# A change to a kernel

A Trainium2 kernel in raw Bass. Each change is traced through the code before it is run; then its result is given, and at the end why.

## The inputs

From the reference program:

~~~python
D_MODEL = 1024
BATCH = 1
SEQ = 512
DEPTH = 2
GRID_W = 64
CTX_LEN = 256
N_EVEN = (DEPTH + 1) // 2
N_ODD = DEPTH // 2
N_MOD = 6
ATT_WIDTH = D_MODEL // 2
HY_WIDTH = D_MODEL - ATT_WIDTH
ATT_V_DIM = 128
ATT_HEADS = ATT_WIDTH // ATT_V_DIM
ATT_QK_DIM = ATT_V_DIM // 2
Q_COLS = ATT_HEADS * 2 * ATT_QK_DIM
K_COLS = ATT_HEADS * 2 * ATT_QK_DIM
V_COLS = ATT_HEADS * ATT_V_DIM
KV_START = Q_COLS
HY_START = Q_COLS + K_COLS + V_COLS
HY_COLS = 3 * HY_WIDTH
IN_COLS = HY_START + HY_COLS
Q_BLOCK = 128
ROPE_BASE = 10000.0
HY_POS_EMB = 33
HY_FILTER_HIDDEN = 64
HY_SHORT_CONV = 3
HY_DECAY_TARGET = 1e-2
HY_FAST_DECAY_PCT = 0.3
HY_SLOW_DECAY_PCT = 1.5
HY_FILTER_STD = 0.005
POOL_WINDOWS = (2, 4, 8, 16)
POOL_GROUPS = len(POOL_WINDOWS)
POOL_GROUP_DIM = D_MODEL // POOL_GROUPS
D_FF = 4 * D_MODEL
NORM_EPS = 1e-6
SUBLN_EPS = 1e-5
LRU_WIDTH = D_MODEL
LRU_BLOCKS = 8
LRU_BLOCK_W = LRU_WIDTH // LRU_BLOCKS
CONV_W = 4
LRU_C = 8.0
MLA_HEADS = 8
QK_NOPE = 128
QK_ROPE = 64
def setup_inputs(seed=0):
    out = dict(first_inputs(seed))
    for name, value in second_inputs(seed + 1).items():
        if name != "x":
            out[name + "_2"] = value
    return out
def setup_inputs(seed=0):
    import zlib
    import numpy as np
    out = dict(_drawn_inputs(seed))
    spreads = {}
    factors = {'norm1_g': 3.292,
     'mix_b_out': 6.543,
     'lam_q1': 7.462,
     'lam_k1': 3.005,
     'lam_q2': 8.0,
     'lam_k2': 6.724,
     'subln_g': 5.003,
     'hy_conv_b': 8.0,
     'hy_pos_b1': 8.0,
     'hy_freq1': 8.0,
     'hy_pos_b2': 7.807,
     'hy_freq2': 8.0,
     'pool_scale': 4.847,
     'conv_b_2': 4.994,
     'lru_ba_2': 47.095,
     'lru_bx_2': 21.934,
     'q_norm_g_2': 8.0,
     'kv_norm_g_2': 8.0,
     'final_norm_g_2': 26.456}
    for name, (base, spread) in spreads.items():
        noise = np.random.default_rng([zlib.crc32(name.encode()), seed]).standard_normal(out[name].shape)
        drawn = base * np.exp(spread * noise) if base else spread * noise
        out[name] = jnp.asarray(drawn.astype(out[name].dtype))
    for name, factor in factors.items():
        out[name] = (out[name] * factor).astype(out[name].dtype)
    return out
~~~

## The kernel

This version passes the check below. Parts that the changes do not touch are left out, as marked.

~~~python
import math
import numpy as np
import concourse.bass as bass
from concourse import mybir
D, T, C = 1024, 512, 256
P = 128
KD = D // P
FF = 4 * D
F2 = -(-8 * D // (3 * 256)) * 256
SLOT = 2048
RING = 3
ADA_COLS = 384
ADA_N = 6 * D // ADA_COLS
ADA_DEEP = 4
CTX_ADA_N = -(-2 * D // ADA_COLS)
MODS_N = 6 * D // P
LATE_AT = CTX_ADA_N * ADA_COLS // P
LATE_N = MODS_N - LATE_AT
# ... lines 19 to 53 left out
class Stage:
    def __init__(self, index, name, slots, kt, mt):
# ... lines 56 to 60 left out
        self.ada = {}
def make_stages():
# ... lines 63 to 71 left out
    columns = [(0, LATE_AT + n, n) for n in range(LATE_N)]
    late = [(i, s) for i in range(4) for s in range(stages[i].slots)]
    for (i, s), count in zip(late, (1, 1, 3, 3, 5, 5, 3, 3, 3, 2, 1)):
        stages[i].ada[s] = columns[:count]
        del columns[:count]
    assert not columns
    for n, first in enumerate((5, 9, 18)):
        section = [(st, s) for st in stages[first:first + 4] for s in range(st.slots)][1:-1]
        for i, (st, s) in enumerate(section):
            at, to = (MODS_N * j // len(section) for j in (i, i + 1))
            st.ada[s] = [(n + 1, m, LATE_N + n * MODS_N + m) for m in range(at, to)]
# ... lines 83 to 90 left out
        self.sem = ctx.enter_context(nc.semaphore(name))
        self.step, self.raised, self.seen = step, 0, {}
    def next(self, me, n=1):
# ... lines 94 to 99 left out
    def count(self, ins, sig):
        sig.raised += 1
        self.last = (sig, sig.raised)
        return ins
# ... lines 104 to 106 left out
def build(nc, a, out):
# ... lines 108 to 112 left out
    with ctx:
# ... lines 114 to 138 left out
        ring_f = place("ring_f32", [P, RING, 4, T], at=wh_at)
# ... lines 140 to 142 left out
        big = place("big", [P, 32, T])
        ada_at = cursor[0]
        ada_w = place("ada_w", [P, 2, D])
        cond_row = place("cond_row", [P, D])
# ... lines 147 to 163 left out
        gainc = place("gain_ctx", [P, 8])
        decay4 = place("lru_decay", [P, 16])
        cols = place("cols", [P, 32])
        sp = place("softplus", [P, 3, 16])
        shift_acc = place("shift_acc", [P, 2 * P])
        shift_out = place("shift_out", [P, 2])
        warm = place("warm", [P, 1])
        eps12 = place("eps12", [P, 1])
        eps_ones = place("eps_ones", [P, P])
        hid_h = place("hidden_hi", [P, 16, T], f32r, at=big_at)
        hid_l = place("hidden_lo", [P, 16, T], f32r, at=big_at + 4 * 16 * T)
        ch = place("ctx_hi", [P, KD, C], f32r, at=small_at)
        cz = place("ctx_mod", [P, KD, C], at=small_at + 4 * KD * C)
        cl = place("ctx_lo", [P, KD, C], f32r, at=small_at + 4 * KD * C)
        lamp, eps6, eps5, lame, neglam, postg = (cols[:, 0:2], cols[:, 2:3], cols[:, 3:4], cols[:, 4:6],
                                                 cols[:, 6:7], cols[:, 7:8])
        fb = cols[:, 8:10]
        sums, rsum = cols[:, 16:20], cols[:, 20:24]
        negmax = cols[:, 12:16]
        q_bias = cols[:, 24:28]
        ps = ctx.enter_context(nc.psum_tensor("psum", [P, 8, T], f32))
        def B(i, n=T):
            return ps[:, i, 0:n]
        def V(name, j=0, n=1, p=P):
            return vec[0:p, VEC[name][0] + j:VEC[name][0] + j + n]
        signals = {}
        def S(name, step=1):
            if name not in signals:
                signals[name] = Signal(nc, ctx, name, step)
            return signals[name]
        def L(name):
            return S(name, 16)
        w_loaded = [L("w_loaded%d" % r) for r in range(RING)]
        w_hi_ready, w_split = S("w_hi_ready"), S("w_split")
        slots = [(st, s) for st in stages for s in range(st.slots)]
        taken, hid_hi_ready = S("taken"), S("hid_hi_ready")
        slot_done = S("slot_done")
# ... lines 201 to 207 stand in the diff
        ada_used, ada_cols, ada_read = S("ada_used"), S("ada_cols"), S("ada_read")
        mixed, mlp1, mlp2 = stages[0:5], stages[5:9], stages[9:13]
        apart = (0, 1, mixed[4].slot0, mixed[4].slot0 + 1)
        hybrid = [stages[13:22], stages[22:31]]
        sites = [Site(n, *x) for n, x in enumerate((
            (mlp1[0], (0, 24), True), (mlp2[0], (1, 24), False),
            (hybrid[0][0], (0, 0), False), (hybrid[0][5], (0, 24), True),
            (hybrid[1][0], (1, 0), False), (hybrid[1][5], (1, 24), True)))]
        site_of = {x.g0: x for x in sites}
        merged = sites[2]
        x_used, scaled = S("x_used"), S("scaled")
        part_squared, part_hi = S("part_squared"), S("part_hi")
        sum_added = S("sum_added")
        alone_h, alone_l = hid_h[:, 8:16, :], hid_l[:, 8:16, :]
        def unscaled(site):
            return (alone_h, alone_l) if site.apart else (xh, xl)
        first_sum, first_root = staging[:, 0, :], small[:, 4, :]
        engines = {n: Engine(nc, ctx, n) for n in ("sync", "scalar", "tensor", "vector", "gpsimd")}
        KT1 = big[:, 4:10, :].rearrange("p a t -> p (a t)").rearrange("p (h n) -> p h n", h=HEADS1)
        def four(x):
            return x.rearrange("p a t -> p (a t)").rearrange("p (t n) -> p t n", t=4)
        QK2 = ([small[:, 0, :], small[:, 1, :], small[:, 2, :], small[:, 3, :], rstd[:]],
               [big[:, 19 + n, :] for n in range(5)])
        V2 = (four(staging), four(big[:, 28:30, :]))
        first_norms = {T: (t1[:], rstd[:]), C: (big[:, 31, 0:C], staging[:, 0, 0:C])}
        tanh_of = (big[:, 28, :], staging[:, 0, :])
        latent2 = staging[:, 1, :]
        exp_rows = (big[:, 30, :], big[:, 31, :], sq[:, 0, :])
        steps2 = 4 * HEADS2
        w_q = extra[:, 4:6, :].rearrange("p a t -> p (a t)")[:, 0:768].rearrange("p (k n) -> p k n", k=2)
        w_k, w_v = extra[:, 5, 256:512], shift_acc[:, :]
        ahead = {2: (0, 1), 3: (2, 3), 4: (4, 5), 5: (6, 7), 6: (8,)}
        LRU_W = small[:, 0:4, :].rearrange("p a t -> p (a t)").rearrange("p (g n) -> p g n", g=16)
        steps1 = [(hd, q) for hd in range(HEADS1) for q in range(T // P)]
        def rows1(n):
            e = big[:, 24:27, :] if n % 2 == 0 else extra[:, 0:3, :]
            return e.rearrange("p a t -> p (a t)")[:, 0:KEYS1]
        other1 = extra[:, 3:6, :].rearrange("p a t -> p (a t)")[:, 0:KEYS1]
        ring_in = [raw[:, r, :].rearrange("p (a t) -> p a t", a=4) for r in range(RING)]
        decay, dft_in, dft_back = ring_in
        u_cols, u_spec = ring_f[:, 0], (ring_f[:, 1], ring_f[:, 2])
        taps_diff = xz[:, 4:8, :]
# ... lines 250 to 263 stand in the diff
            return uses1[2 * n:2 * n + 2] if 2 * n < len(uses1) else (None, None)
        for n, (hd, q) in enumerate(steps1):
            for name in (*fill_of(n), ("osum", hd - 1) if hd and q == 1 else None):
                if name:
                    fill_at[name] = len(fill_at) + 1
        fill_at["osum", HEADS1 - 1] = len(fill_at) + 1
        pads = small[:, 0:5, :].rearrange("p a t -> p (a t)")[:, 0:4 * (T + 2 * PAD)].rearrange("p (b n) -> p b n", b=4)
        block = ctx.enter_context(nc.Block())
        @block.sync
        def _(eng):
            me = engines["sync"]
            me.e = eng
            def load(dst, src, sig):
                me.count(eng.dma_start(dst, src).then_inc(L(sig).sem, 16), L(sig))
            def load_first_ada(n):
                b = n % ADA_DEEP
                if n >= ADA_DEEP:
                    eng.wait_ge(ada_cols.sem, n - ADA_DEEP + 1)
                for half in range(2):
                    eng.dma_start(first_w[:, b, half, :], a["ada_first"][2 * n + half]).then_inc(first_loaded[b].sem, 16)
            def load_slot(st, s):
                g = st.slot0 + s
                if g >= RING:
                    eng.wait_ge(slot_done.sem, g - RING + 1)
                eng.dma_start(raw[:, g % RING, 0:st.floats], a["w%d" % st.index][s]).then_inc(w_loaded[g % RING].sem, 16)
            def load_stage(st, first=0):
                for s in range(first, st.slots):
                    load_slot(st, s)
            load(vec[:], a["vec"], "vec_loaded")
            load_first_ada(0)
            for half in range(2):
                k4 = slice(4 * half, 4 * half + 4)
                load(h[:, k4, :], a["xT"].rearrange("(k p) t -> p k t", p=P)[:, k4, :], "x_loaded%d" % half)
            load(big[:, 0:4, :].rearrange("p a (b t) -> p (a b) t", t=C),
                 a["ctxT"].rearrange("(k p) t -> p k t", p=P), "ctx_loaded")
            for n in range(1, ADA_DEEP):
                load_first_ada(n)
# ... lines 301 to 306 left out
            load(cond_row[:], a["c_row"], "row_loaded")
# ... lines 308 to 332 left out
            load(cond_row[:], a["c_row"], "row_loaded")
# ... lines 334 to 344 left out
            eng.wait_ge(ada_read.sem, LATE_N + MODS_N)
            load(cond_row[:], a["c2_row"], "row_loaded")
            load(big[:, 8:12, :], a["pool_inv"].rearrange("g p t -> p g t"), "pool_loaded")
            load(big[:, 12:16, :], a["pool_w"].rearrange("p (a n) -> p a n", a=4), "pool_loaded")
            for st in mlp2:
                load_stage(st, 2 if st is mlp2[0] else 0)
            for l in range(2):
                load_slot(hybrid[l][0], 0)
                load_slot(hybrid[l][0], 1)
                load_slot(hybrid[l][0], 2)
                load(small[:, 0:4, :], a["lru_w"][l].rearrange("p (a n) -> p a n", a=4), "lru_loaded")
                for st in hybrid[l][:4]:
                    load_stage(st, 3 if st is hybrid[l][0] else 0)
                load_slot(hybrid[l][4], 0)
                load_slot(hybrid[l][4], 1)
                for pair in range(HEADS2 // 2):
                    if pair:
                        eng.wait_ge(S("proj_out").sem, 9 * (4 * l + pair))
                    load(w_q, a["w_uq"][l, pair].rearrange("k p n -> p k n"), "proj_loaded")
                    load(w_k, a["w_ukv"][l, pair, :, 0:256], "proj_loaded")
                    load(w_v, a["w_ukv"][l, pair, :, 256:512], "proj_loaded")
                load_stage(hybrid[l][4], 2)
                if l == 0:
                    eng.wait_ge(S("values2").sem, HEADS2)
                    load(cond_row[:], a["c2_row"], "row_loaded")
                for st in hybrid[l][5:]:
                    load_stage(st)
            for k in range(KD):
                eng.wait_ge(S("out_ready").sem, k + 1)
                load(out[k * P:(k + 1) * P, :], h[:, k, :], "stored")
            eng.wait_ge(L("stored").sem, 16 * (KD))
        @block.gpsimd
        def _(eng):
            me = engines["gpsimd"]
            me.e = eng
            g = nc.gpsimd
            def load_columns(stages):
                for st in stages:
                    for s in range(st.slots):
                        for layer, m, n in st.ada.get(s, ()):
                            if n in (0, LATE_N):
# ... lines 386 to 394 stand in the diff
                odd = odd_parts["u", part, f]
                me.count(g.tensor_tensor(plus, minus, odd, ALU.add).then_inc(me.done.sem, 1), me.done)
                eng.wait_ge(*me.own())
# ... lines 398 to 405 stand in the diff
        def _(eng):
            me = engines["tensor"]
            me.e = eng
            mm = nc.tensor.matmul
            def banks_free(g):
                st, s = slots[g]
                if g in site_of:
                    eng.wait_ge(scaled.sem, 2 * site_of[g].index + 2)
                elif st.takes:
                    eng.wait_ge(taken.sem, st.taken0 + (s + 1) * st.takes)
                else:
                    eng.wait_ge(evacuated.sem, st.evac0 + (s + 1) * st.outs)
            def three(o, w_h, w_l, x_h, x_l, first, last):
                mm(o, w_h, x_h, start=first, stop=False)
                mm(o, w_h, x_l, start=False, stop=False)
                return mm(o, w_l, x_h, start=False, stop=last)
            def slot(st, s, x_h, x_l, wait_k=None, x_read=None, order=None):
                g = st.slot0 + s
                r, b = g % 2, g % RING
                eng.wait_ge(w_split.sem, g + 1)
                if g >= 2:
                    banks_free(g - 2)
                if st.name == "v":
                    for o in range(KEYS1 // P):
                        dst = ps[:, 2 * r + (0, 1, 4)[o // 2], (o % 2) * 256:(o % 2) * 256 + 256]
                        for k in range(st.kt):
                            w = slice(k * 256, k * 256 + 256)
                            t = slice(o * P, o * P + P) if o < 4 else slice((o - 4) * P, (o - 3) * P)
                            t_h, t_l = (x_h[:, k, t], x_l[:, k, t]) if o < 4 else (ch[:, k, t], cl[:, k, t])
                            ins = three(dst, t_h, t_l, wh[:, b, w], wl[:, b, w], k == 0, k == st.kt - 1)
                else:
                    order = order or range(st.kt)
                    for k in order:
                        if wait_k:
                            wait_k(k)
                        for m in range(st.mt):
                            w = slice((k * st.mt + m) * P, (k * st.mt + m + 1) * P)
# ... lines 443 to 524 left out
            eng.wait_ge(L("ident_loaded").sem, L("ident_loaded").next(me))
# ... lines 526 to 544 left out
            def filter_layer(n):
                fill_free()
                if n == 0:
                    eng.wait_ge(L("filter_loaded").sem, L("filter_loaded").next(me, 4))
# ... lines 549 to 551 left out
                else:
                    eng.wait_ge(S("sines").sem, 1)
                    for r in range(2):
                        rows = slice(64 * r, 64 * r + 64)
                        ins = mm(ps[rows, 7, 0:256], small[rows, 6, 64:128], hidden1[rows, :],
                                 start=True, stop=True, tile_position=(64 * r, 64 * r))
                filled(ins)
            def taps(t, half):
                fill_free()
                if t == 0 and half == 0:
                    eng.wait_ge(L("filter_w_loaded").sem, L("filter_w_loaded").next(me, 2))
                    eng.wait_ge(S("sines").sem, 2)
                rows = slice(64 * (t // 2), 64 * (t // 2) + 64)
                filled(mm(B(7), hidden2[rows, t % 2 * P:(t % 2 + 1) * P], filter_w[rows, half, :], start=True, stop=True))
            def spectrum(of, part, f, odd):
                fill_free()
                if of == "u":
                    if (part, f, odd) == (0, 0, 0):
                        eng.wait_ge(L("dft_loaded").sem, L("dft_loaded").next(me))
                    src = u_cols
                else:
                    eng.wait_ge(S("taps_used").sem, 4)
                    src = taps_diff if part else taps_sum
                at = 256 * part + f * P
                for t in (2 * odd, 2 * odd + 1):
                    ins = mm(B(7), dft_in[:, t, at:at + P], src[:, t, :], start=t % 2 == 0, stop=t % 2 == 1)
                filled(ins)
            def fill(use):
                if use is None:
                    return
                if use[0] == "angle":
# ... lines 583 to 587 left out
            def back(j):
                if j == 0:
                    eng.wait_ge(S("product_ready").sem, 2)
                    eng.wait_ge(L("dft_back_loaded").sem, L("dft_back_loaded").next(me))
                    eng.wait_ge(S("exp1").sem, 2 * len(steps1))
                    eng.wait_ge(S("turned1").sem, len(steps1))
                for odd in range(2):
                    at = slice(256 * odd, 256 * odd + 256)
                    for i in range(4):
                        f, part = i // 2, i % 2
                        ins = mm(ps[:, 2 + j, at], k_spec[part][2 * f + odd][:, j * P:(j + 1) * P], dft_back[:, i, at],
# ... lines 599 to 633 left out
            eng.wait_ge(L("pool_loaded").sem, L("pool_loaded").next(me, 2))
# ... lines 635 to 644 left out
            for l in range(2):
                products(hybrid[l][0], xh, xl)
                eng.wait_ge(L("lru_loaded").sem, L("lru_loaded").next(me))
# ... lines 648 to 665 left out
                def proj2(pair, o):
                    if o == 0:
                        eng.wait_ge(L("proj_loaded").sem, L("proj_loaded").next(me, 3))
# ... lines 669 to 729 left out
        def _(eng):
# ... lines 731 to 733 left out
            def first_squares(tiles, n, at, loaded):
                for k, x in enumerate(tiles):
                    if k in loaded:
                        eng.wait_ge(L(loaded[k]).sem, 16)
# ... lines 738 to 753 left out
            def row_sigmoid(n):
                eng.wait_ge(L("row_loaded").sem, 16 * n)
                act(ada_w[:, 0, :], cond_row[:], ACT.Sigmoid).then_inc(S("row_sigmoid").sem, 1)
# ... lines 757 to 825 left out
            def angle_sine(st, s):
                if st is mlp1[1] and s in (2, 4):
                    eng.wait_ge(S("angles2").sem, S("angles2").next(me))
                    at = small[:, 5 if s == 2 else 6, :]
                    me.count(act(at, at, ACT.Sin).then_inc(S("sines2").sem, 1), S("sines2"))
# ... lines 831 to 863 left out
            eng.wait_ge(L("vec_loaded").sem, L("vec_loaded").next(me))
# ... lines 865 to 895 left out
            stage(mixed[2], lambda s, o, r, dst: act(
                dst[:, 0:256], ps[:, 2 * r + (0, 1, 4)[o // 2], (o % 2) * 256:(o % 2) * 256 + 256], ACT.Copy))
            def hyena_in(s, o, r, dst):
                j = 2 * s + o
                act(big[:, 16 + j if j < 8 else 20 + j, :], B(2 * r + o), ident_f, bias=conv_b1[:, j:j + 1], scale=V("conv_w1", j))
                return act(dst, B(2 * r + o), ident_f, bias=V("mix_b_in", 12 + j))
            stage(mixed[3], hyena_in)
            def exps1(n, use=None):
                for c in range(2):
                    if c == 1:
                        fill(use)
                    eng.wait_ge(S("negmax1").sem, S("negmax1").next(me))
                    if c == 0:
                        eng.wait_ge(S("turns1").sem, max(0, n - 1))
                        dst = rows1(n)
                    else:
                        eng.wait_ge(S("weights1").sem, max(0, n))
                        dst = other1
                    me.count(act(dst, ps[:, 2 * c:2 * c + 2, :].rearrange("p a t -> p (a t)")[:, 0:KEYS1],
                                         ACT.Exp, bias=negmax[:, 2 * (n % 2) + c:2 * (n % 2) + c + 1],
                                         accum_out=sums[:, 2 * (n % 2) + c:2 * (n % 2) + c + 1]).then_inc(S("exp1").sem, 1), S("exp1"))
                    eng.wait_ge(*me.own())
            def osq1(hd):
                eng.wait_ge(S("values1").sem, hd + 1)
                me.count(act(sq[:, 0, :], B(6), ACT.Square).then_inc(S("osq1").sem, 1), S("osq1"))
                eng.wait_ge(*me.own())
            def oroot1(hd):
                eng.wait_ge(S("fill_out").sem, fill_at["osum", hd])
                eng.wait_ge(S("root_used").sem, S("root_ready").raised)
                me.count(act(rstd[:], B(7), ACT.Ln, bias=eps5, scale=1.0 / P).then_inc(S("fill_read").sem, 1), S("fill_read"))
                eng.wait_ge(S("fill_read").sem, fill_at["osum", hd])
                me.count(act(rstd[:], rstd[:], ACT.Exp, scale=-0.5).then_inc(S("root_ready").sem, 1), S("root_ready"))
                eng.wait_ge(*me.own())
            def fill(use):
                if use is None or use[0] in ("angle", "tap"):
                    return
                eng.wait_ge(S("fill_out").sem, fill_at[use])
# ... lines 933 to 951 stand in the diff
                act(u_cols[:, :, j * P:(j + 1) * P], B(4 + j).rearrange("p (t n) -> p t n", n=P), ACT.Copy).then_inc(S("u_turned").sem, 1)
            for n, (hd, q) in enumerate(steps1):
                if n + 1 < len(steps1):
                    exps1(n + 1, fill_of(n)[0])
                eng.wait_ge(S("turns1").sem, n + 1)
                if q == 0:
                    eng.wait_ge(S("values1").sem, max(0, hd))
                me.count(act(small[:, 0:6, q * P:(q + 1) * P],
                                        ps[:, 4:6, :].rearrange("p a t -> p (a t)")[:, 0:KEYS1].rearrange("p (j t) -> p j t", t=P),
                                        ACT.Copy).then_inc(S("turned1").sem, 1), S("turned1"))
                eng.wait_ge(*me.own())
                if hd and q == 0:
                    osq1(hd - 1)
                fill(fill_of(n)[1])
                if n in (0, 2):
                    sine(n // 2)
                if hd and q == 1:
                    oroot1(hd - 1)
                if n == len(steps1) - 2:
                    eng.wait_ge(S("filter_sums").sem, 4)
                    split_hi(mixed[4].slot0)
            osq1(HEADS1 - 1)
            oroot1(HEADS1 - 1)
            eng.wait_ge(S("product_ready").sem, 2)
            split_hi(mixed[4].slot0 + 1)
            bias_out = V("mix_b_out", 0, 8)
            row_sigmoid(2)
            ready_root()
            for s in range(mixed[4].slots):
                evacuate(mixed[4], s, lambda s, o, r, dst: act(dst, B(2 * r + o), ident_f, bias=bias_out[:, 2 * s + o:2 * s + o + 1]))
                for m in (2 * s, 2 * s + 1):
                    eng.wait_ge(staging_used.sem, mixed[4].staged0 + m + 1)
                    tile_part(m, sites[0])
            scaled_his(sites[0])
            mlp(mlp1)
            root()
            for k in range(KD):
# ... lines 989 to 996 left out
            for l in range(2):
# ... lines 998 to 1052 left out
                def exps2(n):
# ... lines 1054 to 1057 left out
                    act(exp_rows[c][:, 0:keys], B(2 + c, keys), ACT.Exp, bias=negmax[:, c:c + 1],
                        accum_out=sums[:, c:c + 1]).then_inc(S("exp2").sem, 1)
# ... lines 1060 to 1085 left out
        def _(eng):
# ... lines 1087 to 1196 left out
                eng.wait_ge(*me.own())
                me.count(v.scalar_tensor_tensor(dst, scratch, -TWO_PI_MID, dst, ALU.mult, ALU.add).then_inc(me.done.sem, 1), me.done)
                eng.wait_ge(*me.own())
                me.count(v.scalar_tensor_tensor(dst, scratch, -TWO_PI_LO, dst, ALU.mult, ALU.add).then_inc(me.done.sem, 1), me.done)
                eng.wait_ge(*me.own())
                if turn:
                    me.count(v.tensor_scalar(dst, dst, turn * 2 * math.pi, None, ALU.add).then_inc(me.done.sem, 1), me.done)
                    eng.wait_ge(*me.own())
                return v.tensor_scalar(dst, dst, SIN_MAX, -SIN_MAX, ALU.min, ALU.max)
            def split_lo(g):
                st = slots[g][0]
                r, n = g % RING, st.floats
                eng.wait_ge(w_hi_ready.sem, g + 1)
                v.tensor_tensor(wl[:, r, 0:n], raw[:, r, 0:n], wh[:, r, 0:n].bitcast(f32), ALU.subtract).then_inc(w_split.sem, 1)
            def split_ahead(st, s):
                g = st.slot0 + s + 2
                if g in site_of:
                    shift_products(site_of[g])
                if g < len(slots) and g not in apart and g - 2 not in site_of:
                    split_lo(g)
            def staged(st, s, o, fn):
                if o == 0:
                    split_ahead(st, s)
                q = st.staged0 + s * st.outs + o
                eng.wait_ge(evacuated.sem, st.evac0 + s * st.outs + o + 1)
                fn(staging[:, q % 2, :], q)
                eng.wait_ge(staging_used.sem, q + 1)
            def used(ins, q, wait=False):
                ins.then_inc(staging_used.sem, 1)
                me.last = (staging_used, q + 1)
                if wait:
                    eng.wait_ge(staging_used.sem, q + 1)
            def row_silu(n):
                eng.wait_ge(S("row_sigmoid").sem, n)
                me.count(v.tensor_tensor(cond_row[:], cond_row[:], ada_w[:, 0, :], ALU.mult).then_inc(S("row_made").sem, 1), S("row_made"))
                eng.wait_ge(*me.own())
            def modulation(st, s):
# ... lines 1234 to 1242 stand in the diff
                if st is mlp1[1] and s == 1:
                    eng.wait_ge(L("pos2_loaded").sem, L("pos2_loaded").next(me))
                    me.count(v.tensor_copy(sq[:, 0, :], small[:, 4, :].bitcast(i32)).then_inc(me.done.sem, 1), me.done)
                    eng.wait_ge(*me.own())
                    me.count(v.tensor_scalar(small[:, 7, :], sq[:, 0, :], 0.0, None, ALU.is_equal).then_inc(me.done.sem, 1), me.done)
                    eng.wait_ge(*me.own())
                    me.count(v.tensor_scalar(sq[:, 0, :], sq[:, 0, :], V("inv_freq"), None, ALU.mult).then_inc(me.done.sem, 1), me.done)
                    eng.wait_ge(*me.own())
                    me.count(reduce_angle(small[:, 5, :], sq[:, 0, :], 0.25, t1[:]).then_inc(S("angles2").sem, 1), S("angles2"))
                    eng.wait_ge(*me.own())
                if st is mlp1[1] and s == 3:
                    me.count(reduce_angle(small[:, 6, :], sq[:, 0, :], 0, t1[:]).then_inc(S("angles2").sem, 1), S("angles2"))
                    eng.wait_ge(*me.own())
                if st is mlp1[1] and s == 5:
                    eng.wait_ge(S("sines2").sem, S("sines2").next(me, 2))
                    me.count(v.tensor_scalar(small[:, 6, :], small[:, 6, :], V("rope_sign"), None, ALU.mult).then_inc(me.done.sem, 1), me.done)
                    eng.wait_ge(*me.own())
            def mlp(section, gate, next_gain, site=None):
                buf, col = gate
                for st in section:
                    if st is section[-1]:
                        next_gain()
                    for s in range(st.slots):
                        g, r = st.slot0 + s, (st.slot0 + s) % 2
                        split_ahead(st, s)
                        if st.name == "up":
                            for o in range(2):
                                q, k = st.staged0 + 2 * s + o, 2 * s + o
                                eng.wait_ge(evacuated.sem, st.evac0 + 2 * s + o + 1)
                                used(v.tensor_tensor(t1[:], staging[:, q % 2, :], staging[:, q % 2, :], ALU.mult), q, wait=True)
                                eng.wait_ge(hid_hi_ready.sem, hid_hi_ready.next(me))
                                me.count(v.tensor_tensor(hid_l[:, k, :], t1[:], hid_h[:, k, :].bitcast(f32), ALU.subtract).then_inc(x_ready.sem, 1), x_ready)
                                eng.wait_ge(*me.own())
                        elif st.name == "gateup":
                            eng.wait_ge(evacuated.sem, st.evac0 + s + 1)
                            if g in site_of:
                                ins = v.scalar_tensor_tensor(t1[:], sq[:, 1, :], shift_out[:, 1:2], staging[:, s % 2, :],
# ... lines 1280 to 1346 left out
            eng.wait_ge(L("vec_loaded").sem, L("vec_loaded").next(me))
# ... lines 1348 to 1418 left out
            eng.wait_ge(L("rope1_loaded").sem, L("rope1_loaded").next(me))
            eng.wait_ge(L("vbias_loaded").sem, L("vbias_loaded").next(me))
# ... lines 1421 to 1445 left out
                    eng.wait_ge(*me.own())
            for s in range(6):
                for o in range(2):
                    j = 2 * s + o
                    dst = big[:, 16 + j if j < 8 else 20 + j, :]
                    if j == 11:
                        max1(0)
                    def conv(x, q):
                        me.count(v.scalar_tensor_tensor(dst[:, 1:T], x[:, 0:T - 1], V("conv_w0", j), dst[:, 1:T], ALU.mult, ALU.add).then_inc(me.done.sem, 1), me.done)
                        eng.wait_ge(*me.own())
                        used(v.scalar_tensor_tensor(dst[:, 0:T - 1], x[:, 1:T], V("conv_w2", j), dst[:, 0:T - 1],
                                                    ALU.mult, ALU.add), q, wait=True)
                        if j >= 8:
                            me.count(v.tensor_tensor(big[:, 12 + j, :], big[:, 12 + j, :], dst, ALU.mult).then_inc(me.done.sem, 1), me.done)
                            eng.wait_ge(*me.own())
                    staged(mixed[3], s, o, conv)
                modulation(mixed[3], s)
            me.count(v.tensor_copy(cols[:, 29:30], cols[:, 30:31]).then_inc(S("proj1_ready").sem, 1), S("proj1_ready"))
            eng.wait_ge(*me.own())
            def combine1(n):
                at = 2 * (n % 2)
                eng.wait_ge(S("exp1").sem, S("exp1").next(me, 2))
                me.count(v.reciprocal(rsum[:, at:at + 2], sums[:, at:at + 2]).then_inc(me.done.sem, 1), me.done)
                eng.wait_ge(*me.own())
                me.count(v.tensor_tensor(rsum[:, at + 1:at + 2], rsum[:, at + 1:at + 2], neglam, ALU.mult).then_inc(me.done.sem, 1), me.done)
                eng.wait_ge(*me.own())
                me.count(v.tensor_scalar(rows1(n), rows1(n), rsum[:, at:at + 1], None, ALU.mult).then_inc(me.done.sem, 1), me.done)
                eng.wait_ge(*me.own())
                me.count(v.scalar_tensor_tensor(rows1(n), other1, rsum[:, at + 1:at + 2], rows1(n),
                                                            ALU.mult, ALU.add).then_inc(S("weights1").sem, 1), S("weights1"))
                eng.wait_ge(*me.own())
            def head1(hd):
                me.count(v.scalar_tensor_tensor(t1[:], B(6), postg, rstd[:], ALU.mult, ALU.mult).then_inc(S("root_used").sem, 1), S("root_used"))
                eng.wait_ge(*me.own())
                me.count(v.tensor_copy(xh[:, hd, :], t1[:]).then_inc(S("head1").sem, 1), S("head1"))
                eng.wait_ge(*me.own())
                me.count(v.tensor_tensor(xl[:, hd, :], t1[:], xh[:, hd, :].bitcast(f32), ALU.subtract).then_inc(x_ready.sem, 1), x_ready)
# ... lines 1483 to 1489 stand in the diff
                me.count(reduce_angle(angle, x, 0, turns).then_inc(S("angles").sem, 1), S("angles"))
                eng.wait_ge(*me.own())
            def tap_rows(t, half):
                eng.wait_ge(S("fill_out").sem, fill_at["tap", t, half])
                if t == 0 and half == 0:
                    eng.wait_ge(L("decay_loaded").sem, L("decay_loaded").next(me))
                to = t1[:] if half else sq[:, 1, :]
                v.tensor_tensor(to, B(7), decay[:, t, :], ALU.mult).then_inc(S("fill_read").sem, 1)
                eng.wait_ge(S("fill_read").sem, fill_at["tap", t, half])
                if half:
                    if t == 0:
                        me.count(v.memset(t1[0:1, :], 0.0).then_inc(me.done.sem, 1), me.done)
                        eng.wait_ge(*me.own())
                    me.count(v.tensor_tensor(taps_sum[:, t, :], sq[:, 1, :], t1[:], ALU.add).then_inc(me.done.sem, 1), me.done)
                    me.count(v.tensor_tensor(taps_diff[:, t, :], sq[:, 1, :], t1[:], ALU.subtract).then_inc(S("taps_used").sem, 1), S("taps_used"))
                    eng.wait_ge(*me.own())
            def filter_sums(part, f):
                eng.wait_ge(S("fill_read").sem, fill_at["k", part, f, 1])
                plus, minus = (k_spec[part][2 * f + i] for i in range(2))
                odd = odd_parts["k", part, f]
                me.count(v.tensor_tensor(plus, minus, odd, ALU.add).then_inc(me.done.sem, 1), me.done)
                eng.wait_ge(*me.own())
# ... lines 1512 to 1518 stand in the diff
                me.count(v.tensor_tensor(sq[:, 1, :], us, kr, ALU.mult).then_inc(me.done.sem, 1), me.done)
                eng.wait_ge(*me.own())
                me.count(v.tensor_tensor(us, ur, ks, ALU.mult).then_inc(me.done.sem, 1), me.done)
                eng.wait_ge(*me.own())
                me.count(v.tensor_tensor(ur, ur, kr, ALU.mult).then_inc(me.done.sem, 1), me.done)
                eng.wait_ge(*me.own())
                me.count(v.tensor_tensor(us, us, sq[:, 1, :], ALU.add).then_inc(me.done.sem, 1), me.done)
                me.count(v.tensor_tensor(ur, ur, t1[:], ALU.subtract).then_inc(me.done.sem, 1), me.done)
                eng.wait_ge(*me.own())
            def times(f):
                for part in range(2):
                    plus, minus = u_spec[part][:, 2 * f, :], u_spec[part][:, 2 * f + 1, :]
                    me.count(v.tensor_tensor(k_spec[part][2 * f], plus, minus, ALU.add).then_inc(me.done.sem, 1), me.done)
                    done = S("product_ready") if part else me.done
                    me.count(v.tensor_tensor(k_spec[part][2 * f + 1], plus, minus, ALU.subtract).then_inc(done.sem, 1), done)
                eng.wait_ge(*me.own())
            def fill(use):
                if use and use[0] == "tap":
                    tap_rows(use[1], use[2])
                elif use and use[0] == "angle":
                    filter_angle(use[1])
            combine1(0)
            for n, (hd, q) in enumerate(steps1):
                if n + 1 < len(steps1):
                    max1(n + 1, (0,))
                fill(fill_of(n)[0])
                if n + 1 < len(steps1):
                    max1(n + 1, (1,))
                if hd and q == 2:
                    inverse_root()
                if hd and q == 3:
                    head1(hd - 1)
                if n + 1 < len(steps1):
                    combine1(n + 1)
                fill(fill_of(n)[1])
                for what in BEHIND.get(n, ()):
                    if what[0] == "sums":
                        filter_sums(what[1], what[2])
                    elif what[0] == "product":
                        product(what[1], what[2])
                    else:
                        times(what[1])
# ... lines 1561 to 1577 left out
            eng.wait_ge(ada_read.sem, LATE_N)
            gains(gain[:, :], mods[:, 0, 32:40], V("norm2_g0", 0, 8))
            row_silu(2)
            eng.wait_ge(L("ident_loaded").sem, 16)
            eng.wait_ge(L("causal_loaded").sem, 16)
# ... lines 1583 to 1588 left out
            def pool_gains():
                eng.wait_ge(ada_read.sem, LATE_N + 16)
# ... lines 1591 to 1595 left out
            eng.wait_ge(ada_read.sem, LATE_N + MODS_N)
# ... lines 1597 to 1599 left out
            eng.wait_ge(L("pool_loaded").sem, L("pool_loaded").next(me, 2))
# ... lines 1601 to 1641 left out
            def merged_gains():
                eng.wait_ge(ada_read.sem, LATE_N + MODS_N + 16)
# ... lines 1644 to 1647 left out
            for l in range(2):
                eng.wait_ge(ada_read.sem, LATE_N + (2 + l) * MODS_N)
# ... lines 1650 to 1725 left out
                def weights2(n):
                    q, c = n % 4, n % 3
                    eng.wait_ge(S("exp2").sem, n + 1)
                    me.count(v.reciprocal(rsum[:, c:c + 1], sums[:, c:c + 1]).then_inc(me.done.sem, 1), me.done)
# ... lines 1730 to 1761 left out
                def lru_gains():
                    eng.wait_ge(ada_read.sem, LATE_N + 2 * MODS_N + 16)
# ... lines 1764 to 1778 left out
def layouts(i):
# ... lines 1780 to 1785 left out
    for n in range(2):
        v.update({"ada_b%d" % n: i["ada_b"][n], "ada_b%d" % (n + 2): i["b_ada_2"][n],
# ... lines 1788 to 1800 left out
    f["vec"] = np.ascontiguousarray(np.concatenate([packed[k] for k, _ in _WIDTHS], 1))
# ... lines 1802 to 1806 left out
    for n in range(4):
        w = (i["ada_w"] if n < 2 else i["w_ada_2"])[n % 2]
        if n == 0:
            first = w.reshape(2, 4, P, ADA_N, ADA_COLS).transpose(3, 0, 2, 1, 4).reshape(2 * ADA_N, P, 4 * ADA_COLS)
            f["ada_first"] = np.ascontiguousarray(first[:2 * CTX_ADA_N])
            w = w[:, LATE_AT * P:]
        f["ada%d" % n] = np.ascontiguousarray(w.T.reshape(-1, P, D))
# ... lines 1814 to 1882 left out
~~~

## The check

Each version is built for the chip and then run in the instruction-level simulator with its race detector on. The run must end, and the outputs must be finite and agree with the reference within bounds. A version can fail by a data race, a semaphore race, a deadlock, NaN or inf, wrong values, a read of memory that it has not written, or a refusal by the build. The simulator fills memory that was never written with NaN and refuses most reads of bytes that still belong to an earlier tile.

## Change 1, to the kernel above

~~~diff
--- before.py
+++ after.py
@@ -201,7 +201,14 @@
         evacuated = S("evacuated")
         staging_used = S("staging_used")
         x_ready = S("x_ready")
-        ada_loaded = [L("ada_loaded0"), L("ada_loaded1")]
+        ada_loaded = [L("ada_loaded0"), L("ada_loaded1"), L("ada_loaded2")]
+        ada_third = big[:, 26:28, :].rearrange("p a t -> p (a t)")
+        def ada_place(n):
+            if n < LATE_N:
+                b, nth = n % 3, n // 3 + 1
+            else:
+                b, nth = n % 2, LATE_N // 3 + (n - LATE_N) // 2 + 1
+            return ada_third if b == 2 else ada_w[:, b, :], ada_loaded[b], nth
         first_rows = first_home[:, :, :]
         first_loaded = [L("first_loaded%d" % b) for b in range(ADA_DEEP)]
         first_w = big[:, 4:28, :].rearrange("p a t -> p (a t)").rearrange("p (b h n) -> p b h n", b=ADA_DEEP, h=2)
@@ -250,14 +257,14 @@
         hidden1, hidden2 = big[:, 27, 0:256], big[:, 31, 0:256]
         filter_w = staging
         k_spec = ([small[:, 6, :], small[:, 7, :], staging[:, 0, :], staging[:, 1, :]], [big[:, 27 + f, :] for f in range(4)])
-        uses1 = [("angle", 0), ("u", 0, 0, 0), ("u", 0, 0, 1), ("u", 0, 1, 0), ("angle", 1), ("u", 0, 1, 1)]
-        uses1 += [("u", 1, f, odd) for f in range(2) for odd in range(2)]
+        uses1 = [("angle", 0), ("u", 0, 0, 0), ("u", 0, 0, 1), ("u", 1, 0, 0), ("angle", 1), ("u", 1, 0, 1)]
         uses1 += [("tap", t, half) for t in range(4) for half in range(2)]
-        uses1 += [("k", part, f, odd) for f in range(2) for part in range(2) for odd in range(2)]
+        uses1 += [(of, part, f, odd) for of, f in (("k", 0), ("u", 1), ("k", 1)) for part in range(2) for odd in range(2)]
         odd_parts = {("u", part, f): big[:, 28 + f, :] for part in range(2) for f in range(2)}
-        odd_parts.update({("k", part, f): ring_f[:, 0, 2 * f + part] for part in range(2) for f in range(2)})
-        BEHIND = {9: [("sums", 0, 0)], 10: [("sums", 1, 0)], 11: [("product", 0, 0), ("sums", 0, 1)],
-                  12: [("product", 0, 1), ("sums", 1, 1)], 13: [("times", 0), ("product", 1, 0)], 14: [("product", 1, 1)],
+        odd_parts.update({("k", part, 0): big[:, 30 + part, :] for part in range(2)})
+        odd_parts.update({("k", part, 1): ring_f[:, 0, part] for part in range(2)})
+        BEHIND = {7: [("sums", 0, 0)], 8: [("sums", 1, 0)], 9: [("product", 0, 0)], 10: [("product", 0, 1)],
+                  11: [("times", 0), ("sums", 0, 1)], 12: [("sums", 1, 1)], 13: [("product", 1, 0)], 14: [("product", 1, 1)],
                   15: [("times", 1)]}
         fill_at = {}
         def fill_of(n):
@@ -386,9 +393,10 @@
                                 eng.wait_ge(S("row_made").sem, 1 if n == 0 else 2)
                             if n == LATE_N + 2 * MODS_N:
                                 eng.wait_ge(S("values2").sem, HEADS2)
-                            if n >= 2:
-                                eng.wait_ge(ada_read.sem, n - 1)
-                            eng.dma_start(ada_w[:, n % 2, :], a["ada%d" % layer][m - LATE_AT if layer == 0 else m]).then_inc(ada_loaded[n % 2].sem, 16)
+                            if n >= 3:
+                                eng.wait_ge(ada_read.sem, n - 2 if n < LATE_N else n - 1)
+                            place_of_n, loaded, _ = ada_place(n)
+                            eng.dma_start(place_of_n, a["ada%d" % layer][m - LATE_AT if layer == 0 else m]).then_inc(loaded.sem, 16)
             def mirrored(part, f):
                 eng.wait_ge(S("fill_read").sem, fill_at["u", part, f, 1])
                 plus, minus = (u_spec[part][:, 2 * f + i, :] for i in range(2))
@@ -398,8 +406,8 @@
                 me.count(g.tensor_tensor(minus, minus, odd, ALU.subtract).then_inc(S("mirrored").sem, 1), S("mirrored"))
                 eng.wait_ge(*me.own())
             load_columns(mixed)
-            for part in range(2):
-                for f in range(2):
+            for f in range(2):
+                for part in range(2):
                     mirrored(part, f)
             load_columns(stages[5:])
         @block.tensor
@@ -933,19 +941,21 @@
                 of, part, f, odd = use
                 if odd:
                     if of == "u" and part:
-                        eng.wait_ge(S("mirrored").sem, f + 1)
+                        eng.wait_ge(S("mirrored").sem, 2 * f + 1)
                     dst = odd_parts[of, part, f]
                 elif of == "u":
                     dst = u_spec[part][:, 2 * f + 1, :]
                 else:
-                    if (part, f) == (0, 0):
-                        eng.wait_ge(S("mirrored").sem, 4)
+                    if part == 0:
+                        eng.wait_ge(S("mirrored").sem, 2 * f + 2)
+                    if (part, f) == (1, 1):
+                        eng.wait_ge(S("filter_sums").sem, 2)
                     dst = k_spec[part][2 * f + 1]
                 act(dst, B(7), ACT.Copy).then_inc(S("fill_read").sem, 1)
                 eng.wait_ge(S("fill_read").sem, fill_at[use])
             def sine(n):
                 eng.wait_ge(S("angles").sem, n + 1)
-                act((hidden1, hidden2)[n], ring_f[:, 2, 1, 0:256], ACT.Sin).then_inc(S("sines").sem, 1)
+                act((hidden1, hidden2)[n], ring_f[:, 2, 2, 256:512], ACT.Sin).then_inc(S("sines").sem, 1)
             exps1(0)
             for j in range(4):
                 eng.wait_ge(S("u_turns").sem, j + 1)
@@ -1234,9 +1244,9 @@
                 for layer, m, n in st.ada.get(s, []):
                     if layer >= 2 and m == 0:
                         eng.wait_ge(L("row_loaded").sem, 16 * (layer + 1))
-                    b = n % 2
-                    eng.wait_ge(ada_loaded[b].sem, 16 * (n // 2 + 1))
-                    me.count(v.tensor_tensor_reduce(ada_w[:, b, :], ada_w[:, b, :], cond_row[:], 1.0, V("ada_b%d" % layer, m),
+                    at_n, loaded, nth = ada_place(n)
+                    eng.wait_ge(loaded.sem, 16 * nth)
+                    me.count(v.tensor_tensor_reduce(at_n, at_n, cond_row[:], 1.0, V("ada_b%d" % layer, m),
                                                     ALU.mult, ALU.add, mods[:, layer % 2, m:m + 1]).then_inc(ada_read.sem, 1), ada_read)
                     eng.wait_ge(*me.own())
             def rotary2(st, s):
@@ -1483,7 +1493,7 @@
                 eng.wait_ge(*me.own())
             def filter_angle(n):
                 eng.wait_ge(S("fill_out").sem, fill_at["angle", n])
-                x, angle, turns = (ring_f[:, 2, r, 0:256] for r in range(3))
+                x, angle, turns = ring_f[:, 2, 2, 0:256], ring_f[:, 2, 2, 256:512], ring_f[:, 2, 3, 0:256]
                 v.tensor_scalar(x, B(7, 256), V("freq%d" % (n + 1)), fb[:, n:n + 1],
                                 ALU.mult, ALU.add).then_inc(S("fill_read").sem, 1)
                 eng.wait_ge(S("fill_read").sem, fill_at["angle", n])
@@ -1512,7 +1522,7 @@
                 me.count(v.tensor_tensor(minus, minus, odd, ALU.subtract).then_inc(S("filter_sums").sem, 1), S("filter_sums"))
                 eng.wait_ge(*me.own())
             def product(f, mirror):
-                eng.wait_ge(S("mirrored").sem, 4)
+                eng.wait_ge(S("mirrored").sem, 2 * f + 2)
                 i = 2 * f + mirror
                 ur, us, kr, ks = u_spec[0][:, i, :], u_spec[1][:, i, :], k_spec[0][i], k_spec[1][i]
                 me.count(v.tensor_tensor(t1[:], us, ks, ALU.mult).then_inc(me.done.sem, 1), me.done)
~~~

### Trace

1. Inventory, in the diff's order.
- Hunk 1: a third column buffer, `ada_third` = `big[:, 26:28]`, semaphore `ada_loaded2`, and `ada_place(n)`.
- Hunk 2: new order of `uses1`; k odd parts move to big 30, big 31 and `ring_f[:, 0, part]`; new `BEHIND`.
- Hunk 3: gpsimd's wait before a column load, and the load's place.
- Hunk 4: `mirrored` runs with f outside.
- Hunk 5: scalar thresholds on `mirrored` and `filter_sums`; the sine reads `ring_f[:, 2, 2, 256:512]`.
- Hunk 6: `modulation` uses `ada_place`.
- Hunk 7: `filter_angle` scratch moves to ring tiles (2,2) and (2,3).
- Hunk 8: `product` waits `2 * f + 2`.

2. Counts for the columns. CTX_ADA_N = ceil(2048/384) = 6, LATE_AT = 18, LATE_N = 30. For n < 30 each of three buffers gets 10 loads: n=0,1,2 give nth 1; n=27,28,29 give nth 10. n=30 gives b=0, nth = 10+0+1 = 11; n=31 gives b=1, nth 11; n=32 gives b=0, nth 12. Both sides use the same function, so `16 * nth` matches.

3. Does any load overwrite an unread column? n=3 waits `ada_read` >= 1 (column 0 read). n=29 waits 27, so column 26 is read. n=30 goes to b=0, last used by 27, and waits 29, which covers reads 0..28. n=31 goes to b=1, last used by 28, and waits 30. n=32 waits 31. No two loads of one semaphore are in flight together, so no intermediate count of 16 is shared. This closes. The third load, n=2, now has no `ada_read` wait, which is right for a fresh buffer if big 26:28 is free.

4. Is big 26:28 free at n=2? `first_w` is big 4:28 in four parts of six tiles; part 3 is big 22:28 and is read for first block 3. The gpsimd queue has passed only `row_made` >= 1 when it issues n=2. `row_made` 1 comes from `row_silu(1)`, whose position is in left-out lines of the vector engine. `modulation` in mixed[0] follows it, and the first blocks feed the gains used before that stage. The deciding lines are left out; this remains a risk and not a finding. The rope tables' place is also left out.

5. When do later writers reach big 26 and 27? `rows1(0)` is the first `KEYS1` = 768 columns of big 24:27, so big 24 and half of big 25 and not big 26 or 27; it is written by `exps1(0)` behind `negmax1`. The late counts 1,1,3,3,5,5,3,3,3,2,1 sum to 30 over eleven slots; with six slots in mixed[3] and two in each earlier stage, column 29 falls in mixed[3] slot 4. The vector engine calls `max1(0)` at j == 11, in slot 5, after `modulation(mixed[3], 4)` and its `me.own()` wait. So scalar's write follows the last read. Hidden1 in big 27 is later still. `hyena_in` writes 16..23 and 28..31, never 24..27. Closed.

6. Fill positions. Indices: 0 angle0, 1 u000, 2 u001, 3 u100, 4 angle1, 5 u101, 6-13 taps, 14,15 k00, 16,17 k10, 18,19 u01, 20,21 u11, 22,23 k01, 24,25 k11. That is 26 uses, as before, two per step, n = 0..12. Angle 1 stays at step 2, which agrees with `if n in (0, 2): sine(n // 2)`.

7. The gpsimd order. `mirrored` counts: (part 0, f 0) 1, (1,0) 2, (0,1) 3, (1,1) 4. Scalar's u101 writes big 28 over u001's odd part and waits 2·0+1 = 1. u111 writes big 29 and waits 3, which needs only fill 19. k000 waits 2, needing fill 5; k010 waits 4, needing fill 21 at step 10. Every wait points backward in fill order, so no cycle arises here.

8. Moved scratch. u100 now writes `u_spec[1][1]`, ring tile (2,1), at index 3, before angle 1. `filter_angle` no longer uses tiles 0 or 1: x and angle are the two halves of tile (2,2), turns is in (2,3). Does angle 1 overwrite what sine 0 reads? Tensor waits `sines` >= 1 before layer 1, and vector waits that `fill_out`. Does the later write of tile 2 by `mirrored(1, 1)` catch sine 1? Tensor waits `sines` >= 2 before the taps; scalar's fills and gpsimd's wait follow from that. u110 writes tile (2,3) after `angles` 2. Both halves hold 256 columns, and sine's new operand is the same address that `angle` names.

9. k parts of f=0. k000 writes small 7, k001 big 30. k100 writes `k_spec[1][1]` = big 28; the u odd part there was consumed by count 2, already waited for at k000. k101 writes big 31, where hidden2 sits in columns 0:256; its readers are the tap matmuls, issued earlier on tensor and followed by the fill, and matmuls complete in order by the Trainium skill's TensorE page. `filter_sums(1, 0)` writes big 27 at step 8: hidden1 was read at step 2.

10. k parts of f=1. k011 writes `ring_f[:, 0, 0]` over u_cols; the last u matmul is index 21, before 23. k110 writes big 30 over k001's odd part: the added `filter_sums` >= 2 wait covers it, since count 1 is the (0,0) sum. `filter_sums(1, 1)` writes big 29, which held u odd parts of f=1; scalar waited `mirrored` 4 at k010, before the `fill_read` the vector engine waits for. `split_hi` at step 14 overwrites ring slot 12 % 3 = 0 and waits `filter_sums` >= 4, reached at step 12.

11. The BEHIND schedule. Sums (0,0) at step 7 need index 15, which is step 7's second fill; sums (1,0) at 8 need 17; sums (0,1) at 11 need 23; sums (1,1) at 12 need 25. Vector has done `combine1(n + 1)` before waiting, so scalar's exps for that step are not blocked. Products of f=0 at 9 and 10 wait `mirrored` 2 and follow both sums. They touch tiles 0 and 1 of `u_spec`, while the f=1 fills touch tiles 2 and 3. `times(0)` at 11 writes small 6, 7 and big 27, 28, all consumed by the products. Products of f=1 wait 4; `times(1)` gives `product_ready` 2, after which `split_hi(slot0 + 1)` and `back` proceed. t1 and `sq[:, 1]` are shared with the taps and head1 on the same engine with own waits; osq1 uses `sq[:, 0]`.

12. Left-out sync lines decide when the ring is reloaded. The last fill is still k111 at index 25, so a wait naming it keeps its meaning. Operands of the moved instructions stay SBUF on gpsimd and legal elsewhere.

13. Weighing: no printed line yields a fault. The riskiest new access is the DMA of column 2 into big 26:28 against the first weights' readers, closed only by `row_made` >= 1 as far as shown; the most delicate printed reuse, big 30, is closed by `S("filter_sums").sem, 2`. The forecast is a pass, with a data race on big 26:28 as the main alternative.

Verdict before the run: it passes the check (chance of passing: 77 in 100).

### Result

The version passed the check.

## Why change 1 passed

A near version failed with a data race:

~~~text
RaceCondition: Single-core race (core 0)
WRITE(ring_f32_58) without proper synchronization with prior op READ(ring_f32_58) which is Activation instruction #128, but this WRITE is only synchronized with Activation instructions through #127.
Prior Instruction I-12366 : ACT Activation wait:S[angles]>=2 out=[dt.float32@big_60_set+15872:[[16384, 128], [1, 256]]] in=[dt.float32@ring_f32_58_set+4608:[[6144, 128], [1, 256]], 0, 1, 0] func=ActivationFunctionType.Sin  update:S[sines]++1
[cut]
~~~

From that version to this one:

~~~diff
--- before.py
+++ after.py
@@ -956,5 +956,5 @@
             def sine(n):
                 eng.wait_ge(S("angles").sem, n + 1)
-                act((hidden1, hidden2)[n], ring_f[:, 2, 1, 0:256], ACT.Sin).then_inc(S("sines").sem, 1)
+                act((hidden1, hidden2)[n], ring_f[:, 2, 2, 256:512], ACT.Sin).then_inc(S("sines").sem, 1)
             exps1(0)
             for j in range(4):
@@ -1494,5 +1494,5 @@
             def filter_angle(n):
                 eng.wait_ge(S("fill_out").sem, fill_at["angle", n])
-                x, angle, turns = (ring_f[:, 2, r, 0:256] for r in range(3))
+                x, angle, turns = ring_f[:, 2, 2, 0:256], ring_f[:, 2, 2, 256:512], ring_f[:, 2, 3, 0:256]
                 v.tensor_scalar(x, B(7, 256), V("freq%d" % (n + 1)), fb[:, n:n + 1],
                                 ALU.mult, ALU.add).then_inc(S("fill_read").sem, 1)
~~~

The tightest place is the scratch of the sine argument. Fill 3, `("u", 1, 0, 0)`, now puts an unfinished spectrum in ring tile (2,1) before angle 1 runs. What keeps it intact is `x, angle, turns = ring_f[:, 2, 2, 0:256], ring_f[:, 2, 2, 256:512], ring_f[:, 2, 3, 0:256]`, with the sine reading `ring_f[:, 2, 2, 256:512]`. Tiles 2 and 3 are next written by fill 20 and `mirrored(1, 1)`, both after sine 1.

In the near version the sine read tile (2,1): element 2·2048 + 512 = 4608, the message's offset, with `S[angles]>=2`, hence sine 1. The message cuts off the writer. Likely it is gpsimd's `mirrored(1, 0)`, which writes that tile. It waits only for fill 5, which scalar issues directly before `sine(n // 2)` at n = 2; that fits "#127" against #128. The rule is from the message and code: a wait on one instruction does not cover the next on that engine. By the code, angle 1 would also have overwritten the spectrum of fill 3 (not run as a value error). A passing run does not prove chip timing.

The trace in hindsight. The forecast was right. Step 8 decided it: fill 3 lands in tile (2,1) and "`filter_angle` no longer uses tiles 0 or 1"; that is the near version's fault, closed. Recounted: 26 fills, ten late loads in each of three buffers, `mirrored` counts 1 to 4, sums due at steps 7, 8, 11 and 12. Steps 4 and 12 rested on left-out lines; the pass settles, for the checker, the doubt over big 26:28 and the ring reloads. Step 13 ranked that load as riskiest, though the tile of step 8 was the closer call.

To carry over. When fills are reordered so that a buffer receives lasting data sooner, check every scratch use of its tiles against the new order. Check too that each later writer on another engine waits for the scratch's last reader, not just the instruction before it.
